# A change to a kernel

A Trainium2 kernel in raw Bass. Each change is traced through the code before it is run; then its result is given, and at the end why.

## The inputs

From the reference program:

~~~python
D_MODEL = 1024
BATCH = 1
SEQ = 1024
DEPTH = 2
DEC_BATCH = 1
DEC_SEQ = 64
PAST_LEN = 512
CHUNK = 64
HEAD_DIM = 64
SB_WIDTH = D_MODEL // 2
SB_HEADS = SB_WIDTH // HEAD_DIM
SGU_WIDTH = D_MODEL // 2
SGU_GROUPS = 8
SGU_GROUP_DIM = SGU_WIDTH // SGU_GROUPS
SGU_CHUNK = 128
QBLK = 128
IN_WIDTH = 3 * SB_WIDTH + 2 * SGU_WIDTH
MIX_WIDTH = SB_WIDTH + SGU_WIDTH
SSM_GROUP = 16
SSM_GROUPS = D_MODEL // SSM_GROUP
SSM_STATE = 64
STEP_MIN = 1e-3
STEP_MAX = 1e-1
_FFN_RAW = (8 * D_MODEL + 2) // 3
FFN_HIDDEN = ((_FFN_RAW + 255) // 256) * 256
N_AB = (DEPTH + 1) // 2
N_SSM = DEPTH // 2
RMS_EPS = 1e-6
kernel_name = 'stream_sb_gmlp_s5_step'
~~~

The reference program's inputs, by name, type and shape:

~~~text
x_prompt: float32 [1, 1024, 1024]
x_sample: float32 [1, 64, 1024]
cache_sb_k: float32 [1, 1, 512, 8, 64]
cache_sb_v: float32 [1, 1, 512, 8, 64]
state_ssm_re: float32 [1, 1, 64, 64]
state_ssm_im: float32 [1, 1, 64, 64]
norm_mix: float32 [2, 1024]
norm_ffn: float32 [2, 1024]
norm_final: float32 [1024]
ab_w_in: float32 [1, 1024, 2560]
sgu_w: float32 [1, 8, 128, 128]
sgu_b: float32 [1, 8, 128]
ab_w_out: float32 [1, 1024, 1024]
ssm_lam_re: float32 [1, 64, 64]
ssm_lam_im: float32 [1, 64, 64]
ssm_log_step: float32 [1, 64]
ssm_b_re: float32 [1, 64, 64, 16]
ssm_b_im: float32 [1, 64, 64, 16]
ssm_c_re: float32 [1, 64, 16, 64]
ssm_c_im: float32 [1, 64, 16, 64]
ssm_d: float32 [1, 1024]
ssm_w_glu: float32 [1, 1024, 2048]
ffn_w_gate: float32 [2, 1024, 2816]
ffn_w_up: float32 [2, 1024, 2816]
ffn_w_down: float32 [2, 2816, 1024]
~~~

## The kernel

This version passes the check below. Parts that the changes do not touch are left out, as marked.

~~~python
from contextlib import ExitStack
import concourse.bass as bass
from concourse import mybir
from concourse.alu_op_type import AluOpType as ALU
F32 = mybir.dt.float32
F32R = mybir.dt.float32r
ACT = mybir.ActivationFunctionType
P = 128
D = 1024
KD = D // P
SEQ, DEC = 1024, 64
T = SEQ + DEC
TILES = [(i * P, min(P, T - i * P)) for i in range((T + P - 1) // P)]
CHUNKS = [(0, 384), (384, 384), (768, 320)]
NC = len(CHUNKS)
HD = 64
HEADS = 8
SB = HEADS * HD
PAST = 512
QT, KT, VT, UT, GT = 0, 4, 8, 12, 16
# ... lines 21 to 27 left out
NCH = T // L
CW = (L + 1) * 16
# ... lines 30 to 47 left out
def build(nc, A, O):
    with ExitStack() as ctx:
        sems = {}
        def sem(name):
            if name not in sems:
                sems[name] = ctx.enter_context(nc.semaphore(name))
            return sems[name]
# ... lines 55 to 57 left out
        def plan(off, *specs):
            got = []
            for name, shape, dt in specs:
                n = 4
                for s in shape[1:]:
                    n *= s
                assert off + n <= SIZE, (name, off + n)
                got.append(nc.alloc_sbuf_tensor_at(name, shape, dt, offset=base + off))
                off += n
            return got + [off]
        ident, ones, cols, off = plan(0, ("ident", [P, P], F32), ("ones", [P, P], F32), ("cols", [P, 64], F32))
        off_a = off
        abuf, fbuf, rms, off = plan(off, ("abuf", [P, 2, 384], F32), ("fbuf", [P, 2, 384], F32), ("rms", [P, 2, 384], F32))
        raw, off_w = plan(off, ("raw", [P, 2, D], F32))
        whi, wlo, off_h = plan(off_w, ("whi", [P, 6, D], F32R), ("wlo", [P, 6, D], F32R))
        hhi, hlo, off_x = plan(off_h, ("hhi", [P, KD * T], F32R), ("hlo", [P, KD * T], F32R))
        x, off_g = plan(off_x, ("x", [P, KD * T], F32))
        gh, gl, off_end = plan(off_g, ("gh", [P, 4 * T], F32R), ("gl", [P, 4 * T], F32R))
        xin, nrow, _ = plan(off_g, ("xin", [P, 2, D], F32), ("nrow", [P, P], F32))
        zst, _ = plan(off_g, ("zst", [P, 2, T], F32))
        tokkv, oa = plan(off_a, ("tokkv", [P, 2, 9, P], F32))
        assert oa <= off_a + 3 * 3072
        zt, tok, wsr, wsT, bT, ug, mg, tri0, _ = plan(
            off_x, ("zt", [P, 2, T], F32), ("tok", [P, 2, 9, P], F32), ("wsr", [P, 8, P], F32), ("wsT", [P, 8, P], F32),
            ("bT", [P, 4, P], F32), ("ug", [P, 2, T], F32), ("mg", [P, 2, 384], F32), ("tri0", [P, P], F32))
        KCOL = T + 64 + PAST
        kS, qS, kst, oa = plan(
            off_x, ("kS", [P, 4, KCOL], F32R),
            ("qS", [P, 4, 2, T], F32R),
            ("kst", [P, T + PAST], F32))
# ... lines 88 to 93 stand in the diff
        assert oa <= off_h
        splo, _ = plan(off_raw, ("splo", [P, 4, 2, 512], F32R))
        eb, bo, co_, pb, _ = plan(off_x, ("eb", [P, 3, 8, NCH], F32), ("bo", [P, 8, 2, P], F32), ("co", [P, 8, 2, CW], F32),
                                  ("pb", [P, 2, GP, L], F32))
        assert _ <= off_g
        ct, bb, pc, sc, ek, par, pp, off_t, = plan(
            off_g + 2 * T * 4, ("ct", [P, 2, GP, 16], F32), ("bb", [P, 2, GP, 16], F32), ("pc", [P, 2, GP, L + 1], F32),
            ("sc", [P, 20, GP], F32), ("ek", [P, 2, GP, 7], F32), ("par", [P, 5, GP], F32), ("pp", [P, 4, GP], F32))
        t1, t2, _ = plan(off_t, ("t1", [P, 8 * CW], F32), ("t2", [P, 8 * CW], F32))
        assert _ <= off_end
        lt, craw, lstep, _ = plan(off_t, ("lt", [P, 5, P], F32), ("craw", [P, 2, 8, 64], F32), ("lstep", [P, 2], F32))
# ... lines 105 to 107 left out
        br, bt, zb1, oa = plan(off_w, ("br", [P, 4, 2, P], F32), ("bt", [P, 4, 2, P], F32), ("zb1", [P, T], F32))
        assert oa <= off_w + 4 * D * 4
        tm, kt, p4, _ = plan(off_w + 6 * D * 4, ("tm", [P, 2, 8, P], F32), ("kt", [P, 8, P], F32), ("p4", [P, 4, GP], F32))
        u, ca, sh, oa = plan(off_h, ("u", [P, 2, 8, NCH], F32), ("ca", [P, 3, 4, 2, CW], F32), ("sh", [P, 2, 2, 4, NCH], F32))
        assert oa <= off_h + KD * T * 4
        yp, _ = plan(off_h + KD * T * 4, ("yp", [P, KD * T], F32))
        e3, xx, v1, v2, v3, w1, w2, yy, zb0, oa = plan(
# ... lines 115 to 117 left out
        assert oa <= off_g
        zb = [zb0, zb1]
        v1, v2, v3, w1, w2 = v1[:], v2[:], v3[:], w1[:], w2[:]
        hp, _ = plan(off_g, ("hp", [P, KD * T], F32))
        fin, fout, _ = plan(off_w - 2 * D * 4 - 3072, ("fin", [P, 4, GP], F32), ("fout", [P, 4, P], F32))
        sq, _ = plan(off_g, ("sq", [P, 6, 384], F32))
        ssum, _ = plan(off_end, ("ssum", [P, NC, 384], F32))
        yf, _ = plan(off_h, ("yf", [P, KD * T], F32))
        yo, _ = plan(off_g, ("yo", [P, 2, D], F32))
        ps = ctx.enter_context(nc.psum_tensor("ps", [P, 8, 512], F32))
        zT = nc.dram_tensor("zT", [IN_TILES * P, T], F32).ap()
        kcT = nc.dram_tensor("kcT", [SB, PAST], F32).ap()
# ... lines 130 to 140 left out
        dneg = rms[:, 1, 0:P]
# ... lines 142 to 154 left out
        def load_slab(sp, t, src, i=None, b=0):
# ... lines 156 to 161 left out
        def slab_hi(act, t, left=None, count=0, i=None, b=0, per=0):
# ... lines 163 to 165 left out
            act.activation(whi[:, slot(t), :], raw[:, t % 2, :], ACT.Copy).then_inc(sem("w_hi"), 1)
        def slab_lo(pool, t, i=None, b=0):
            pool.wait_ge(sem("w_hi"), step(t + 1, i, b))
            pool.tensor_tensor(wlo[:, slot(t), :], raw[:, t % 2, :], whi[:, slot(t), :].bitcast(F32),
                               ALU.subtract).then_inc(sem("w_lo"), 1)
# ... lines 171 to 175 left out
        def eight(pe, out, s, c, ready=None):
            s0, n = CHUNKS[c]
            for k in range(KD):
                if ready:
                    ready(c, k)
                o = k * T + s0
                mm = three(pe, out[:, 0:n], s, k * P, hhi[:, o:o + n], hlo[:, o:o + n], k == 0, k == KD - 1)
            return mm
        def acc(v):
            return ps[:, 4 + v % 4, :]
        def pe_single(pe, t, i=None, b=0, ready=None):
            pe.wait_ge(sem("w_lo"), step(t + 1, i, b))
            for c in range(NC):
                v = NC * t + c
                if v >= 4:
                    pe.wait_ge(sem("acc_used"), step(v - 3, i, NC * b))
                eight(pe, acc(v), slot(t), c, ready).then_inc(sem("acc_ready"), 1)
        def pe_pair(pe, t, v0, i=None, b=0, per=0, ready=None):
            pe.wait_ge(sem("w_lo"), step(t + 2, i, b))
            for c in range(NC):
# ... lines 196 to 198 left out
                if ready:
                    s0, n = CHUNKS[c]
                    for k in range(KD):
                        ready(c, k)
                        o = k * T + s0
# ... lines 204 to 239 left out
        def add_square(pool, k, c, f):
# ... lines 241 to 247 left out
            pool.tensor_tensor(ssum[:, c, 0:n], ssum[:, c, 0:n], sqbuf(k, a)[:, 0:n], ALU.add).then_inc(sem("n_add"), 1)
# ... lines 249 to 261 left out
        def x_in(eng, c):
            last = (3, 6, 9)[c]
            eng.wait_ge(sem("xt_a"), last)
            eng.wait_ge(sem("xt_v"), last)
        def norm_act(act, k, split):
# ... lines 267 to 276 left out
            def his(c, tiles=range(KD)):
                s, n = CHUNKS[c]
                for f in tiles:
                    e = c * KD + f
                    act.wait_ge(sem("n_f"), n_units(k, e + 1))
                    act.activation(hhi[:, f * T + s:f * T + s + n], fbuf[:, e % 2, 0:n], ACT.Copy).then_inc(sem("n_hi"), 1)
# ... lines 283 to 317 left out
        def norm_pool(pool, k):
            for c, (s, n) in enumerate(CHUNKS):
                for f in range(KD):
# ... lines 321 to 323 left out
                    pool.tensor_tensor(hlo[:, o:o + n], fbuf[:, e % 2, 0:n], hhi[:, o:o + n].bitcast(F32),
                                       ALU.subtract).then_inc(sem("n_lo"), 1)
        def h_ready(k):
            return lambda eng: (lambda c, f: eng.wait_ge(sem("n_lo"), n_split(k, KD * c + f + 1)))
# ... lines 328 to 336 left out
        def ffn_sp(sp, f, skip=0):
# ... lines 338 to 354 left out
        def ffn_act(act, f, start_sem, start_count):
# ... lines 356 to 379 left out
            for c in range(NC):
                for m in range(KD):
                    act.wait_ge(sem("acc_used"), f.acc + (PARTS - 1) * KD * NC + c * KD + m + 1)
                    square(act, f.norm + 1, c, m)
                    if f.l == 1:
                        o, n = m * T + CHUNKS[c][0], CHUNKS[c][1]
                        act.activation(yf[:, o:o + n], x[:, o:o + n], ACT.Identity, scale=cols[:, 32 + m:33 + m]).then_inc(sem("yg"), 1)
        def ffn_pool(pool, f):
            def lo(v0, half, i=None):
                for c, (s, n) in enumerate(CHUNKS):
# ... lines 390 to 392 left out
                    pool.tensor_tensor(gl[:, bass.ds(o, n)], fbuf[:, v % 2, 0:n], gh[:, bass.ds(o, n)].bitcast(F32),
                                       ALU.subtract).then_inc(sem("hid_lo"), 1)
# ... lines 395 to 412 left out
        def ffn_pe(pe, f):
            def down(t, v0, h0, i=None, buf=None):
                buf = (i % 2) * (2 * T) if buf is None else buf
                pe.wait_ge(sem("w_lo"), step(t + 2, i, 6))
                for c, (s, n) in enumerate(CHUNKS):
                    pe.wait_ge(sem("hid_lo"), step(h0 + c + 1, i, 6))
                    for m in range(KD):
                        v = v0 + c * KD + m
                        pe.wait_ge(sem("acc_used"), step(v - 3, i, KD * NC))
# ... lines 422 to 437 left out
        def ffn_dve(dve, f):
# ... lines 439 to 449 left out
            def residual(v0, i=None):
                for c, (s, n) in enumerate(CHUNKS):
                    for m in range(KD):
# ... lines 453 to 455 left out
                        dve.tensor_tensor(xo, acc(v)[:, 0:n], xo, ALU.add).then_inc(sem("acc_used"), 1)
# ... lines 457 to 469 left out
        def tp_taken(eng, u):
            if u < TP_V:
                eng.wait_ge(sem("tp_used_v"), u + 1)
            else:
                eng.wait_ge(sem("tp_used_a"), u + 1 - TP_V)
        def kv_pe(pe, m, i=None, t=0):
            pe.wait_ge(sem("acc_used"), step(NC * (KT + m + 1), i, NC * 4))
# ... lines 477 to 481 left out
        def kv_act(act, m):
# ... lines 483 to 488 left out
            act.activation(tokkv[0:DEC, m % 2, 8, :], ps[0:DEC, 2, 256:384], ACT.Copy).then_inc(sem("kv_used"), 1)
# ... lines 490 to 495 left out
        def tr_sp(sp):
# ... lines 497 to 499 left out
            for j in range(4):
                for a in range(2):
                    sp.dma_start(bT[64 * a:64 * a + 64, j, :], A["sgu_b"][0, 2 * j + a:2 * j + a + 1, :].to_broadcast([64, P])
                                 ).then_inc(sem("bT_loaded"), 16)
            for n in range(8, 17):
# ... lines 505 to 520 left out
                if n >= 9:
                    m = n - 1
                    tp_taken(sp, tp_no[(m, 0 if 8 <= m < 12 else 2)])
                    cs = slice((m % 4) * P, (m % 4 + 1) * P)
# ... lines 525 to 533 left out
        def tok_free(eng, n):
            if n >= 10:
                eng.wait_ge(sem(f"tok_out{n % 2}"), 16 * ((n - 8) // 2))
            if n >= 14:
                eng.wait_ge(sem("mix_mm"), NC * (n - 13))
        def tr_pe(pe):
            pe.wait_ge(sem("ws_loaded"), 16)
            pe.wait_ge(sem("acc_used"), NC * IN_TILES)
            for g in range(8):
                mm = pe.transpose(ps[:, 6 + g // 4, (g % 4) * P:(g % 4 + 1) * P], wsr[:, g, :], ident[:])
            mm.then_inc(sem("ws_mm"), 1)
            for u, (n, b) in enumerate(tp_units):
# ... lines 546 to 549 left out
                for r in range(4 if 8 <= n < 12 else 3):
                    if 8 <= n < 12:
                        mm = pe.transpose(ps[:, u % 6, r * P:(r + 1) * P], zt[:, n % 2, r * P:(r + 1) * P], ident[:])
                    else:
                        s, w = TILES[3 * b + r]
                        mm = pe.transpose(ps[0:w, u % 6, r * P:(r + 1) * P], zt[:, n % 2, s:s + w], ident[:])
# ... lines 556 to 558 left out
        def gate_pe(pe, j):
            tp_taken(pe, tp_no[(12 + j, 2)])
            pe.wait_ge(sem("ws_t"), 8)
            for c in range(NC):
# ... lines 563 to 565 left out
                for r in range(3):
                    w = TILES[3 * c + r][1]
                    for a in range(2):
                        mm = pe.matmul(ps[64 * a:64 * a + 64, 6 + s % 2, r * P:r * P + w],
                                       tok[0:w, (12 + j) % 2, 3 * c + r, 64 * a:64 * a + 64], wsT[0:w, 2 * j + a, 0:w],
                                       start=True, stop=True, skip_group_check=True)
                mm.then_inc(sem("mix_mm"), 1)
        def tr_dve(dve):
            for u, (n, b) in enumerate(tp_units[:TP_V]):
# ... lines 575 to 582 left out
                else:
                    dve.tensor_copy(tok[0:DEC, n % 2, 8, :], ps[0:DEC, u % 6, 256:384]).then_inc(sem("tp_part"), 1)
                    dve.wait_ge(sem("tp_part"), sum(1 for m, bb in tp_units[:u + 1] if bb == 2))
# ... lines 586 to 591 left out
            for s in range(4 * NC):
                j, c = divmod(s, NC)
                s0, n = CHUNKS[c]
# ... lines 595 to 597 left out
                for r in range(3):
                    w = TILES[3 * c + r][1]
                    ins = dve.tensor_tensor(mg[:, s % 2, r * P:r * P + w], ps[:, 6 + s % 2, r * P:r * P + w], bT[:, j, 0:w], ALU.add)
# ... lines 601 to 604 left out
                dve.tensor_tensor(mg[:, s % 2, 0:n], mg[:, s % 2, 0:n], ug[:, j % 2, s0:s0 + n], ALU.mult).then_inc(sem("mix_f"), 1)
        def tr_act(act):
            for j in range(4):
# ... lines 608 to 622 left out
                for c in range(NC):
                    s = NC * j + c
                    s0, w = CHUNKS[c]
                    act.wait_ge(sem("mix_f"), 2 * s + 2)
                    o = (4 + j) * T + s0
                    act.activation(hhi[:, o:o + w], mg[:, s % 2, 0:w], ACT.Copy).then_inc(sem("mix_hi"), 1)
        def tr_pool(pool):
# ... lines 630 to 638 left out
            for s in range(4 * NC):
                j, c = divmod(s, NC)
                s0, w = CHUNKS[c]
                o = (4 + j) * T + s0
                pool.wait_ge(sem("mix_hi"), s + 1)
                pool.tensor_tensor(hlo[:, o:o + w], mg[:, s % 2, 0:w], hhi[:, o:o + w].bitcast(F32), ALU.subtract).then_inc(sem("mix_lo"), 1)
        units = []
        for pr in range(HEADS // 2):
            for q0, w, blocks in ((0, 512, range(3, -1, -1)), (512, 512, range(7, -1, -1)), (SEQ, DEC, range(4, -1, -1))):
                blocks = list(blocks)
                for b in blocks:
                    if q0 < SEQ:
                        off = max(0, b * P - q0)
                        units.append(dict(pr=pr, q0=q0, off=off, w=w - off, kc=b * P, vb=b, diag=b * P >= q0))
                    else:
                        units.append(dict(pr=pr, q0=q0, off=0, w=w, kc=SEQ if b == 4 else T + 64 + b * P,
                                          vb=8 if b == 4 else 9 + b, diag=b == 4))
                    units[-1].update(first=b == blocks[0], last=b == blocks[-1], total=w)
        NU = len(units)
        PAIR_U = NU // (HEADS // 2)
# ... lines 659 to 668 stand in the diff
            else:
                eng.wait_ge(sem("u_rest"), i + 1 - group_no[i])
        def k_load(sp, g):
            kr = slice((KT * P + g * HD), (KT * P + g * HD + HD))
            for a in range(2):
                sp.dma_start(kst[64 * a:64 * a + 64, 0:T], zT[kr, :]).then_inc(sem("k_loaded"), 16)
                sp.dma_start(kst[64 * a:64 * a + 64, T:T + PAST], kcT[g * HD:g * HD + HD, :]).then_inc(sem("k_loaded"), 16)
        def q_load(sp, g):
            for a in range(2):
                sp.dma_start(qst[64 * a:64 * a + 64, :], zT[g * HD:g * HD + HD, :]).then_inc(sem("q_loaded"), 16)
        def at_sp(sp):
            sp.wait_ge(sem("mix_lo"), 4 * NC)
            sp.wait_ge(sem("tok_out0"), 16 * 4)
# ... lines 682 to 688 stand in the diff
                    k_load(sp, g)
                    sp.wait_ge(sem("q_lo"), 2 * g)
                    q_load(sp, g)
                if g % 2 == 0:
                    pr = g // 2
                    if pr >= 2:
                        sp.wait_ge(sem("u_pv"), PAIR_U * (pr - 1))
                    cs = slice(pr * P, pr * P + P)
# ... lines 697 to 699 left out
            sp.wait_ge(sem("u_z"), NU)
            sp.dma_start(x[:], xs).then_inc(sem("x_back"), 16)
            sp.wait_ge(sem("u_pv"), NU)
        def at_pool_make(pool):
# ... lines 704 to 709 left out
            pool.memset(kS[:, :, T:T + 64].bitcast(F32), 0.0).then_inc(sem("pool"), 1)
            pool.memset(dneg, 0.0).then_inc(sem("pool"), 1)
# ... lines 712 to 714 left out
            pool.affine_select(out=dneg, in_=dneg, compare_op=ALU.is_gt, fill=NEG, base=0, pattern=[[1, P]],
                               channel_multiplier=-1).then_inc(sem("pool"), 1)
            pool.affine_select(out=esp[:, 0, 0, 0:P], in_=esp[:, 0, 0, 0:P], compare_op=ALU.is_ge, fill=0.0, base=0,
                               pattern=[[-1, P]], channel_multiplier=1).then_inc(sem("pool"), 1)
            pool.affine_select(out=esp[:, 0, 1, 0:P], in_=esp[:, 0, 1, 0:P], compare_op=ALU.is_gt, fill=0.0, base=0,
                               pattern=[[1, P]], channel_multiplier=-1).then_inc(sem("pool"), 1)
# ... lines 721 to 730 stand in the diff
                    act.wait_ge(sem("k_loaded"), 64 * (g + 1))
                    act.activation(kS[:, g % 4, 0:T], kst[:, 0:T], ACT.Copy).then_inc(sem("k_hi"), 1)
                    act.activation(kS[:, g % 4, T + 64:KCOL], kst[:, T:T + PAST], ACT.Copy).then_inc(sem("k_hi"), 1)
                else:
                    act.wait_ge(sem("q_loaded"), 32 * (g + 1))
                    for v in range(2):
                        act.activation(qS[:, g % 4, v, :], qst[:], ACT.Copy).then_inc(sem("q_hi"), 1)
            for g in range(2):
                for s in range(2):
                    prepare(g, s)
            for i in range(-LEAD, NU + 2):
                if 0 <= i < NU:
                    act.wait_ge(sem("u_t"), i + 1)
                    tb = tz[:, i % 4, :, 0:units[i]["w"]]
                    act.activation(tb, tb, ACT.Exp).then_inc(sem("u_w"), 1)
                if i >= 2 and units[i - 2]["last"]:
                    u, g = units[i - 2], group_no[i - 2]
                    act.wait_ge(sem("u_pv"), i - 1)
                    o = u["pr"] * T + u["q0"]
                    act.activation(hhi[:, o:o + u["total"]], ps[:, 6 + g % 2, 0:u["total"]], ACT.Copy).then_inc(sem("o_hi"), 1)
                n = i + LEAD
# ... lines 752 to 758 stand in the diff
                    act.wait_ge(sem("u_e"), 3 * n + 1)
                    act.activation(e, e, ACT.Exp, scale=-1.0).then_inc(sem("u_e"), 1)
                    act.wait_ge(sem("u_e"), 3 * n + 2)
# ... lines 762 to 783 stand in the diff
                    tb = tz[:, i % 4, :, 0:w]
                    dve.wait_ge(sem("u_tri"), i + 1)
                    dve.tensor_tensor(tb, tb, ps[:, 4:6, u["off"]:u["off"] + w], ALU.subtract).then_inc(sem("u_t"), 1)
                c = i + LEAD
                if c < NU:
                    u, w = units[c], units[c]["w"]
                    tb = tz[:, c % 4, :, 0:w]
                    dve.wait_ge(sem("u_z"), c + 1)
# ... lines 792 to 803 stand in the diff
                    e = esp[:, n % 4, :, 0:w]
                    dve.wait_ge(sem("u_e"), 3 * n + 3)
                    dve.scalar_tensor_tensor(e, tz[:, n % 4, :, 0:w], 0.0, e, ALU.max, ALU.add).then_inc(sem("u_sp"), 1)
                if 0 <= n < NU:
                    dve.wait_ge(sem("u_sp"), n + 1)
                    if n >= 2:
                        sums_used(dve, n - 2)
                    w = units[n]["w"]
                    dve.tensor_copy(sphi[:, n % 2, :, 0:w], esp[:, n % 4, :, 0:w]).then_inc(sem("u_sphi"), 1)
                if i >= 2 and units[i - 2]["last"]:
                    u, g = units[i - 2], group_no[i - 2]
                    dve.wait_ge(sem("o_hi"), g + 1)
# ... lines 816 to 824 stand in the diff
                    w = units[n]["w"]
# ... lines 826 to 836 stand in the diff
                h = 2 * (u["pr"] % 2)
                for a in range(2):
# ... lines 839 to 844 stand in the diff
                u, w = units[i], units[i]["w"]
                for a in range(2):
                    out = ps[:, 4 + a, u["off"]:u["off"] + w]
                    for j, r in enumerate((sphi[:, i % 2, a, 0:w], splo[:, i % 4, a, 0:w])):
                        mm = pe.matmul(out, mat[:], r, start=mat is tri and u["first"] and j == 0, stop=True, skip_group_check=True)
                return mm
            def values(i):
                u, g = units[i], group_no[i]
                pe.wait_ge(sem("u_w"), i + 1)
                if u["first"] and g >= 2:
                    pe.wait_ge(sem("o_lo"), g - 1)
                if pair_start(i):
                    pe.wait_ge(sem("v_loaded"), 48 * (u["pr"] + 1))
                for a in range(2):
                    out = ps[64 * a:64 * a + 64, 6 + g % 2, u["off"]:u["off"] + u["w"]]
# ... lines 860 to 866 stand in the diff
                    pe.wait_ge(sem("u_splo"), i + 1)
                    if units[i]["first"] and i:
                        pe.wait_ge(sem("u_t"), i)
                    sums(i, tri).then_inc(sem("u_tri"), 1)
                if i + LEAD < NU:
                    scores(i + LEAD)
                if i >= 1:
                    values(i - 1)
                if 0 <= i < NU and not units[i]["last"]:
# ... lines 876 to 887 left out
        def prep_pe(pe):
            pe.wait_ge(sem("par_loaded"), 16 * 4)
            pe.wait_ge(sem("step_spread"), 1)
            for n in range(5):
                mm = pe.transpose(ps[:, 4, 64 + n * GP:64 + (n + 1) * GP], lt[0:GP, n, :], ident[0:GP, 0:GP])
            mm.then_inc(sem("par_mm"), 1)
            pe.wait_ge(sem("c_loaded"), 32)
            for q in range(4):
                if q == 3:
                    pe.wait_ge(sem("ct_made"), 2)
                for t in range(4):
                    mm = pe.transpose(ps[0:64, 5 + q % 3, t * P:(t + 1) * P], craw[:, q // 2, 4 * (q % 2) + t, :], ident[:])
                mm.then_inc(sem("c_mm"), 1)
        def prep_dve_in(dve):
            dve.wait_ge(sem("step_loaded"), 16)
            dve.tensor_copy(lt[0:GP, 0, :].rearrange("j (a p) -> j a p", a=2), lstep[0:GP, :].unsqueeze(2).to_broadcast([GP, 2, 64])
# ... lines 904 to 912 left out
        def prep_act_scalars(act, part):
# ... lines 914 to 916 left out
            elif part == 1:
                act.wait_ge(sem("pd_exp"), 1)
                act.activation(S_mag, S_lrs, ACT.Exp).then_inc(sem("pa"), 1)
                act.activation(S_r8, S_lrs, ACT.Exp, scale=float(L)).then_inc(sem("pa"), 1)
# ... lines 921 to 924 left out
        def prep_dve_scalars(dve):
# ... lines 926 to 931 left out
            def cmul(outr, outi, ar, ai, br, bi, t1, t2):
                tt(t1, ar, br, ALU.mult)
                tt(t2, ai, bi, ALU.mult)
                tt(outr, t1, t2, ALU.subtract)
                tt(t1, ar, bi, ALU.mult)
                tt(t2, ai, br, ALU.mult)
                tt(outi, t1, t2, ALU.add)
# ... lines 939 to 943 left out
            own(dve.tensor_scalar(S_k, S_ang, 1.0 / TWO_PI, MAGIC, ALU.mult, ALU.add))
            own(dve.tensor_scalar(S_k, S_k, MAGIC, None, ALU.subtract))
            own(dve.scalar_tensor_tensor(S_r, S_k, -TURN[0], S_ang, ALU.mult, ALU.add))
            own(dve.scalar_tensor_tensor(S_r, S_k, -TURN[1], S_r, ALU.mult, ALU.add))
            own(dve.scalar_tensor_tensor(S_r, S_k, -TURN[2], S_r, ALU.mult, ALU.add))
            own(dve.tensor_scalar(S_r, S_r, 3.1415925, -3.1415925, ALU.min, ALU.max))
            own(dve.scalar_tensor_tensor(S_rc, S_r, -1.0, S_r, ALU.mult, ALU.max))
            dve.tensor_scalar(S_rc, S_rc, -1.0, TWO_PI / 4, ALU.mult, ALU.add).then_inc(sem("pd_ang"), 1)
# ... lines 952 to 956 left out
            for k in (1, 2, 4):
                b = [pc[:, r, :, k:k + 1].to_broadcast([P, GP, k]) for r in range(2)]
# ... lines 959 to 965 left out
            tt(S_a, S_a, S_b, ALU.add)
            own(dve.reciprocal(S_a, S_a))
            own(dve.tensor_scalar(S_nr, pc[:, 0, :, 1], 1.0, None, ALU.subtract))
            tt(S_b, S_nr, lr, ALU.mult)
            tt(S_c, pc[:, 1, :, 1], li, ALU.mult)
            tt(S_b, S_b, S_c, ALU.add)
# ... lines 972 to 974 left out
            tt(S_b, S_b, S_c, ALU.subtract)
# ... lines 976 to 978 left out
            co = [v.unsqueeze(2).to_broadcast([P, GP, 16]) for v in (S_cor, S_coi)]
# ... lines 980 to 982 left out
            tt(v1, v1, v2, ALU.subtract)
            tt(v2, bb[:, 0], co[1], ALU.mult)
            tt(v3, bb[:, 1], co[0], ALU.mult)
            tt(bb[:, 1], v2, v3, ALU.add)
# ... lines 987 to 1001 left out
        def unit(dve, own, re, im, a, b):
            own(dve.tensor_tensor(a, re, re, ALU.mult))
            own(dve.tensor_tensor(b, im, im, ALU.mult))
            own(dve.tensor_tensor(a, a, b, ALU.add))
            own(dve.tensor_scalar(a, a, -0.5, 1.5, ALU.mult, ALU.add))
# ... lines 1007 to 1009 left out
        def prep_dve_block(dve, n):
# ... lines 1011 to 1020 left out
            if kind == 0:
                own(dve.memset(eb[:, 0, :, 0:1], 1.0))
                own(dve.memset(eb[:, 1, :, 0:1], 0.0))
                for m in range(7):
                    k = 1 << m
                    er_, ei_ = eb[:, 0, :, 0:k], eb[:, 1, :, 0:k]
                    br_, bi_ = (ek[:, r, j0:j0 + 8, m:m + 1].to_broadcast([P, 8, k]) for r in range(2))
# ... lines 1028 to 1030 left out
                    tt(eb[:, 0, :, k:2 * k], v1, v2, ALU.subtract)
# ... lines 1032 to 1041 left out
            elif kind == 1:
# ... lines 1043 to 1052 left out
                dve.tensor_tensor(o_[1], v1, v2, ALU.add).then_inc(sem("prep_made"), 1)
# ... lines 1054 to 1078 left out
        def s5_sp(sp):
            for c, (s, n) in enumerate(CHUNKS):
                sp.wait_ge(sem("acc_used"), ACC_FF1 - KD * (2 - c))
# ... lines 1082 to 1138 left out
        def s5_pe(pe):
            def first(f):
# ... lines 1141 to 1160 left out
                for q in range(2):
                    for j in range(4):
                        n = 4 * q + j
                        for a in range(2):
                            mm = pe.matmul(ps[64 * a:64 * a + 64, 4 + n // 3, (n % 3) * NCH:(n % 3 + 1) * NCH],
                                           bt[:, j, q, 64 * a:64 * a + 64], u[:, f % 2, 2 * j + a, :], start=True, stop=True,
                                           skip_group_check=True)
# ... lines 1168 to 1193 left out
        def s5_act(act):
            def first(f):
# ... lines 1196 to 1204 left out
                for b in range(3):
                    n = 3 if b < 2 else 2
                    act.activation(xx[:, 3 * b * NCH:(3 * b + n) * NCH], ps[:, 4 + b, 0:n * NCH], ACT.Copy).then_inc(sem("e_X"), 1)
            def second(f):
# ... lines 1209 to 1211 left out
                for b in range(4):
                    act.activation(yy[:, f % 2].rearrange("p (h l a) n -> p a h l n", l=2, a=2)[:, b // 2, b % 2],
                                   ps[:, b, 0:2 * NCH].rearrange("p (l n) -> p l n", l=2), ACT.Copy).then_inc(sem("e_Y"), 1)
# ... lines 1215 to 1231 left out
        def s5_dve(dve):
# ... lines 1233 to 1248 left out
            def scan(f):
# ... lines 1250 to 1267 left out
                dve.tensor_tensor(v2, v2, v3, ALU.add).then_inc(sem("s_rot"), 1)
# ... lines 1269 to 1271 left out
                for q, v in enumerate((v1, v2)):
# ... lines 1273 to 1278 left out
                    dve.tensor_copy(o[:, :, P:P + 1], p4[:, q, 4 * f:4 * f + 4].unsqueeze(2)).then_inc(sem("s_sh"), 1)
                dve.wait_ge(sem("s_sh"), 2 * f + 2)
            def second(f):
                dve.wait_ge(sem(f"z_loaded{f % 2}"), 16 * (f // 2 + 1))
                dve.scalar_tensor_tensor(yp[:, f * T:(f + 1) * T].rearrange("p (n s) -> p s n", s=L),
                                         hp[:, f * T:(f + 1) * T].rearrange("p (s n) -> p s n", s=L), cols[:, 40 + f:41 + f],
                                         zb[f % 2][:].rearrange("p (s n) -> p s n", s=L), ALU.mult, ALU.add).then_inc(sem("y_f"), 1)
# ... lines 1286 to 1294 left out
        def y_split_act(act):
            for c, (s, n) in enumerate(CHUNKS):
                for f in range(KD):
                    o = f * T + s
                    act.wait_ge(sem("y_g"), NF)
                    act.activation(hhi[:, o:o + n], yp[:, o:o + n], ACT.Copy).then_inc(sem("ys_hi"), 1)
        def y_split_lo(eng, odd):
            for c, (s, n) in enumerate(CHUNKS):
                for f in range(odd, KD, 2):
                    o = f * T + s
                    eng.wait_ge(sem("ys_hi"), c * KD + f + 1)
# ... lines 1306 to 1333 left out
        def glu_dve(dve):
            dve.wait_ge(sem("x_back"), 32)
            for q in range(KD):
                for c, (s, n) in enumerate(CHUNKS):
# ... lines 1338 to 1345 left out
                    dve.tensor_tensor(xo, xo, fbuf[:, v % 2, 0:n], ALU.add).then_inc(sem("glu_res"), 1)
        def out_pe(pe):
            for tt, (s, n) in enumerate(TILES):
                c, o = tt // 3, s - CHUNKS[tt // 3][0]
                pe.wait_ge(sem("n_add"), n_adds(4, (KD - 1) * (c + 1)))
                mm = pe.matmul(ps[0:n, 0, tt:tt + 1], ssum[:, c, o:o + n], ones[:, 0:1], start=True, stop=True, skip_group_check=True)
            mm.then_inc(sem("y_sum"), 1)
            for tt, (s, n) in enumerate(TILES):
                pe.wait_ge(sem("yg"), KD * (tt // 3 + 1))
                for b in range(2):
                    if tt >= 2:
                        pe.wait_ge(sem(("yo_v", "yo_a")[b]), tt - 1)
                    for f in range(4):
                        o = (4 * b + f) * T + s
                        mm = pe.transpose(ps[0:n, 4 + (2 * tt + b) % 4, f * P:(f + 1) * P], yf[:, o:o + n], ident[:])
                    mm.then_inc(sem("yo_mm"), 1)
        RT = ((P, slice(0, 8)), (DEC, slice(8, 9)))
        def out_root(act):
            act.wait_ge(sem("y_sum"), 1)
            for n, q in RT:
                act.activation(rms[0:n, 0, q], ps[0:n, 0, q], ACT.Sqrt, bias=epsb[0:n, 0:1], scale=1.0 / D).then_inc(sem("y_root"), 1)
# ... lines 1367 to 1370 left out
        def out_take(eng, b, scaled):
            eng.wait_ge(sem("y_factor"), 2)
            for tt, (s, n) in enumerate(TILES):
                eng.wait_ge(sem("yo_mm"), 2 * tt + b + 1)
                if tt >= 2:
                    eng.wait_ge(sem(f"y_out{tt % 2}"), 16 * (tt // 2))
# ... lines 1377 to 1424 left out
        def _(pool):
            pool.memset(ident[:], 0.0).then_inc(sem("pool"), 1)
# ... lines 1427 to 1429 left out
            pool.affine_select(out=ident[:], in_=ident[:], compare_op=ALU.not_equal, fill=1.0, base=0, pattern=[[-1, P]],
                               channel_multiplier=1).then_inc(sem("ident_made"), 1)
# ... lines 1432 to 1434 left out
            def store(t, i=None, b=0):
                pool.wait_ge(sem("acc_used"), step(NC * (t + 1), i, NC * b))
                r = step(t * P, i, b * P)
                pool.dma_start(zT[bass.ds(r, P), :] if i is not None else zT[r:r + P, :], zst[:, t % 2, :]
# ... lines 1439 to 1473 left out
        def _(act):
            for tt, (s, n) in enumerate(TILES):
                act.wait_ge(sem("xt_mm"), 2 * tt + 2)
                act.activation(x3[:, 4:8, s:s + n], ps[:, (2 * tt + 1) % 4, :].rearrange("p (f n) -> p f n", f=4)[:, :, 0:n], ACT.Copy
# ... lines 1478 to 1482 left out
            for t in range(IN_TILES):
                if t + 2 < IN_TILES:
                    slab_hi(act, t + 2, "acc_ready" if t >= 2 else None, NC * (t - 1))
                if t < 3:
                    prep_act_scalars(act, t)
                if t >= 2:
                    act.wait_ge(sem(f"z_stored{t % 2}"), 16 * (t // 2))
                if 0 <= t - 2 - KT < 8:
                    act.wait_ge(sem("kv_mm"), t - 1 - KT)
# ... lines 1492 to 1498 stand in the diff
            at_act(act)
            act.wait_ge(sem("o_lo"), GROUPS)
            for t in range(-2, 8):
                slab_hi(act, SLAB_OUT + t + 2, "acc_ready" if t >= 2 else None, ACC_OUT + NC * (t - 1))
                if t >= 1:
                    for c in range(NC):
                        act.wait_ge(sem("acc_used"), ACC_OUT + NC * (t - 1) + c + 1)
                        square(act, 1, c, t - 1)
            for c in range(NC):
                act.wait_ge(sem("acc_used"), ACC_FF0 - NC + c + 1)
# ... lines 1509 to 1519 left out
            out_take(act, 1, lambda o, i, r: act.activation(o, i, ACT.Identity, scale=r))
        @block.vector
        def _(dve):
# ... lines 1523 to 1526 left out
                dve.tensor_copy(x3[:, 0:4, s:s + n], ps[:, (2 * tt) % 4, :].rearrange("p (f n) -> p f n", f=4)[:, :, 0:n]
                                ).then_inc(sem("xt_v"), 1)
            dve.wait_ge(sem("cols_made"), 1)
            prep_dve_in(dve)
            norm_dve(dve, 0, 0)
            prep_dve_scalars(dve)
            dve.wait_ge(sem("x_out"), 16)
# ... lines 1534 to 1540 stand in the diff
                for c, (s, n) in enumerate(CHUNKS):
                    v = ACC_OUT + m * NC + c
                    dve.wait_ge(sem("acc_ready"), v + 1)
                    xo = x[:, m * T + s:m * T + s + n]
                    dve.tensor_tensor(xo, acc(v)[:, 0:n], xo, ALU.add).then_inc(sem("acc_used"), 1)
            norm_dve(dve, 1, 16)
# ... lines 1547 to 1556 left out
        def _(pe):
            pe.wait_ge(sem("ident_made"), 1)
            pe.wait_ge(sem("n_loaded"), 16 * 6)
            pe.transpose(ps[:, 4, 0:48], nrow[0:48, :], ident[0:48, 0:48]).then_inc(sem("cols_mm"), 1)
            for tt, (s, n) in enumerate(TILES):
                pe.wait_ge(sem(f"x_loaded{tt % 2}"), 16 * (tt // 2 + 1))
                for b in range(2):
                    if tt >= 2:
                        pe.wait_ge(sem(("xt_v", "xt_a")[b]), tt - 1)
                    for f in range(4):
                        mm = pe.transpose(ps[:, (2 * tt + b) % 4, f * P:f * P + n], xin[0:n, tt % 2, (4 * b + f) * P:(4 * b + f + 1) * P],
                                          ident[0:n, 0:n])
# ... lines 1569 to 1584 left out
            with pe.Fori(0, 2) as i:
                for t in range(5, 9):
                    pe_single(pe, t, i, 4)
                    kv_pe(pe, t - 1 - KT, i)
# ... lines 1589 to 1624 left out
~~~

## The check

Each version is built for the chip and then run in the instruction-level simulator with its race detector on. The run must end, and the outputs must be finite and agree with the reference within bounds. A version can fail by a data race, a semaphore race, a deadlock, NaN or inf, wrong values, a read of memory that it has not written, or a refusal by the build. The simulator fills memory that was never written with NaN and refuses most reads of bytes that still belong to an earlier tile.

## Change 1, to the kernel above

~~~diff
--- before.py
+++ after.py
@@ -88,6 +88,8 @@
         assert oa <= off_end
         tri, comp, qst, oa = plan(off_a, ("tri", [P, P], F32R), ("comp", [P, P], F32R), ("qst", [P, T], F32))
         assert oa <= off_a + 2 * 3072
+        identr, dnegr, oa = plan(off_a + 2 * 3072, ("identr", [P, P], F32R), ("dnegr", [P, P], F32R))
+        assert oa <= off_a + 2 * 3072 + 1536
         off_raw = off_w - 2 * D * 4
         esp, tz, sphi, vv, oa = plan(off_raw, ("esp", [P, 4, 2, 512], F32), ("tz", [P, 4, 2, 512], F32),
                                      ("sphi", [P, 2, 2, 512], F32R), ("vv", [P, 2, 13, P], F32))
@@ -659,10 +661,7 @@
         GROUPS = sum(v["last"] for v in units)
         LEAD = 3
         group_no = {i: sum(v["last"] for v in units[:i]) for i in range(NU)}
-        diags = [sum(v["diag"] for v in units[:i]) for i in range(NU + 1)]
         prep_at = {PAIR_U * (g // 2 - 1) + 4 * (g % 2) + 2 * s + 3: (g, s) for g in range(2, HEADS) for s in range(2)}
-        def copied(i):
-            return i + 1 + diags[i + 1]
         def sums_used(eng, i):
             if units[i]["last"]:
                 eng.wait_ge(sem("u_tri"), i + 1)
@@ -682,7 +681,7 @@
             sp.wait_ge(sem("kv_out0"), 32 * 4)
             sp.wait_ge(sem("tok_out1"), 16 * 4)
             sp.wait_ge(sem("kv_out1"), 32 * 4)
-            sp.wait_ge(sem("at_made"), 2)
+            sp.wait_ge(sem("at_made"), 4)
             for g in range(HEADS):
                 if g:
                     sp.wait_ge(sem("k_lo"), 2 * g)
@@ -721,10 +720,13 @@
             pool.wait_ge(sem("pool"), POOL0 + 9)
             pool.tensor_copy(tri[:], esp[:, 0, 0, 0:P]).then_inc(sem("at_made"), 1)
             pool.tensor_copy(comp[:], esp[:, 0, 1, 0:P]).then_inc(sem("at_made"), 1)
+            pool.wait_ge(sem("ident_made"), 1)
+            pool.tensor_copy(identr[:], ident[:]).then_inc(sem("at_made"), 1)
+            pool.tensor_copy(dnegr[:], dneg).then_inc(sem("at_made"), 1)
         def pair_start(i):
             return i < NU and i % PAIR_U == 0
         def at_act(act):
-            act.wait_ge(sem("at_made"), 2)
+            act.wait_ge(sem("at_made"), 4)
             nc.scalar.preload_act_table_set("natural_log_exp_and_others")
             def prepare(g, s):
                 if s == 0:
@@ -752,7 +754,7 @@
                 if n < NU:
                     w = units[n]["w"]
                     e = esp[:, n % 4, :, 0:w]
-                    act.wait_ge(sem("u_c"), copied(n))
+                    act.wait_ge(sem("u_c"), n + 1)
                     if n >= 4:
                         sums_used(act, n - 4)
                     act.activation(e, tz[:, n % 4, :, 0:w], ACT.Abs).then_inc(sem("u_e"), 1)
@@ -762,22 +764,19 @@
                     act.activation(e, e, ACT.Ln, bias=1.0).then_inc(sem("u_e"), 1)
                 if i in prep_at:
                     prepare(*prep_at[i])
+        def k_low(eng, g, v):
+            d0, s0, n = ((0, 0, T), (T + 64, T, PAST))[v]
+            kl = kS[64:P, g % 4, d0:d0 + n]
+            eng.tensor_tensor(kl, kst[64:P, s0:s0 + n], kl.bitcast(F32), ALU.subtract).then_inc(sem("k_lo"), 1)
+        def q_low(eng, g, v):
+            r = slice(64, P) if v == 0 else slice(0, 64)
+            ql = qS[r, g % 4, v, :]
+            eng.tensor_tensor(ql, qst[r, :], ql.bitcast(F32), ALU.subtract).then_inc(sem("q_lo"), 1)
         def at_dve(dve):
-            def prepare(g, s):
-                if s == 0:
-                    dve.wait_ge(sem("k_hi"), 2 * g + 2)
-                    for d0, s0, n in ((0, 0, T), (T + 64, T, PAST)):
-                        kl = kS[64:P, g % 4, d0:d0 + n]
-                        dve.tensor_tensor(kl, kst[64:P, s0:s0 + n], kl.bitcast(F32), ALU.subtract).then_inc(sem("k_lo"), 1)
-                else:
-                    dve.wait_ge(sem("q_hi"), 2 * g + 2)
-                    for v in range(2):
-                        r = slice(64, P) if v == 0 else slice(0, 64)
-                        ql = qS[r, g % 4, v, :]
-                        dve.tensor_tensor(ql, qst[r, :], ql.bitcast(F32), ALU.subtract).then_inc(sem("q_lo"), 1)
             for g in range(2):
-                for s in range(2):
-                    prepare(g, s)
+                dve.wait_ge(sem("k_hi"), 2 * g + 2)
+                k_low(dve, g, 0)
+                k_low(dve, g, 1)
             for i in range(-LEAD, NU + 2):
                 if 0 <= i < NU:
                     u, w = units[i], units[i]["w"]
@@ -792,12 +791,7 @@
                     if c >= 4:
                         dve.wait_ge(sem("u_pv"), c - 3)
                     b = 2 * (c % 2)
-                    dve.tensor_scalar(tb, ps[:, b:b + 2, 0:w], HD ** -0.5, None, ALU.mult).then_inc(sem("u_c"), 1)
-                    if u["diag"]:
-                        dve.wait_ge(sem("u_c"), c + 1 + diags[c])
-                        dw = min(P, w)
-                        tb = tz[:, c % 4, :, 0:dw]
-                        dve.tensor_tensor(tb, tb, dneg[:, 0:dw].unsqueeze(1).to_broadcast([P, 2, dw]), ALU.add).then_inc(sem("u_c"), 1)
+                    dve.tensor_copy(tb, ps[:, b:b + 2, 0:w]).then_inc(sem("u_c"), 1)
                 n = i + 2
                 if 0 <= n < NU:
                     w = units[n]["w"]
@@ -816,9 +810,13 @@
                     o, m = u["pr"] * T + u["q0"], u["total"]
                     dve.tensor_tensor(hlo[:, o:o + m], ps[:, 6 + g % 2, 0:m], hhi[:, o:o + m].bitcast(F32), ALU.subtract
                                       ).then_inc(sem("o_lo"), 1)
-                if i - 1 in prep_at:
-                    prepare(*prep_at[i - 1])
         def at_pool(pool):
+            for g in range(2):
+                pool.wait_ge(sem("q_hi"), 2 * g + 2)
+                q_low(pool, g, 0)
+                pool.wait_ge(sem("q_lo"), 2 * g + 1)
+                q_low(pool, g, 1)
+                pool.wait_ge(sem("q_lo"), 2 * g + 2)
             for i in range(-LEAD, NU):
                 n = i + 2
                 if 0 <= n < NU:
@@ -826,11 +824,23 @@
                     pool.wait_ge(sem("u_sphi"), n + 1)
                     pool.tensor_tensor(splo[:, n % 4, :, 0:w], esp[:, n % 4, :, 0:w], sphi[:, n % 2, :, 0:w].bitcast(F32),
                                        ALU.subtract).then_inc(sem("u_splo"), 1)
+                for v in range(2):
+                    if i - 1 - v in prep_at:
+                        g, s = prep_at[i - 1 - v]
+                        pool.wait_ge(sem("u_splo"), n + 1)
+                        if s == 0:
+                            pool.wait_ge(sem("k_hi"), 2 * g + 2)
+                            k_low(pool, g, v)
+                            pool.wait_ge(sem("k_lo"), 2 * g + v + 1)
+                        else:
+                            pool.wait_ge(sem("q_hi"), 2 * g + 2)
+                            q_low(pool, g, v)
+                            pool.wait_ge(sem("q_lo"), 2 * g + v + 1)
         def at_pe(pe):
             def scores(i):
                 u = units[i]
                 if i >= 2:
-                    pe.wait_ge(sem("u_c"), copied(i - 2))
+                    pe.wait_ge(sem("u_c"), i - 1)
                 if pair_start(i):
                     pe.wait_ge(sem("k_lo"), 4 * (u["pr"] + 1))
                     pe.wait_ge(sem("q_lo"), 4 * (u["pr"] + 1))
@@ -839,6 +849,9 @@
                     q = u["q0"] + u["off"]
                     out = ps[:, 2 * (i % 2) + a, 0:u["w"]]
                     pe.matmul(out, kS[:, h + a, u["kc"]:u["kc"] + P], qS[:, h + a, 0, q:q + u["w"]], start=True, stop=False)
+                    if u["diag"]:
+                        dw = min(P, u["w"])
+                        pe.matmul(out[:, 0:dw], identr[:], dnegr[:, 0:dw], start=False, stop=False, skip_group_check=True)
                     mm = pe.matmul(out, kS[:, h + a, u["kc"]:u["kc"] + P], qS[:, h + a, 1, q:q + u["w"]], start=False, stop=True)
                 mm.then_inc(sem("u_z"), 1)
             def sums(i, mat):
@@ -860,7 +873,7 @@
                     mm = pe.matmul(out, vv[:, u["pr"] % 2, u["vb"], 64 * a:64 * a + 64], tz[:, i % 4, a, 0:u["w"]],
                                    start=u["first"], stop=True, skip_group_check=True)
                 mm.then_inc(sem("u_pv"), 1)
-            pe.wait_ge(sem("at_made"), 2)
+            pe.wait_ge(sem("at_made"), 4)
             pe.wait_ge(sem("mix_f"), 8 * NC)
             for i in range(-LEAD, NU + 1):
                 if 0 <= i < NU:
@@ -1492,7 +1505,10 @@
                 for c, (s, n) in enumerate(CHUNKS):
                     v = NC * t + c
                     act.wait_ge(sem("acc_ready"), v + 1)
-                    act.activation(zst[:, t % 2, s:s + n], acc(v)[:, 0:n], ACT.Copy).then_inc(sem("acc_used"), 1)
+                    if t < KT:
+                        act.activation(zst[:, t % 2, s:s + n], acc(v)[:, 0:n], ACT.Identity, scale=HD ** -0.5).then_inc(sem("acc_used"), 1)
+                    else:
+                        act.activation(zst[:, t % 2, s:s + n], acc(v)[:, 0:n], ACT.Copy).then_inc(sem("acc_used"), 1)
                 if 0 <= t - 1 - KT < 8:
                     kv_act(act, t - 1 - KT)
             tr_act(act)
@@ -1534,7 +1550,7 @@
             for n in range(12):
                 prep_dve_block(dve, n)
             tr_dve(dve)
-            dve.wait_ge(sem("at_made"), 2)
+            dve.wait_ge(sem("at_made"), 4)
             at_dve(dve)
             dve.wait_ge(sem("x_back"), 16)
             for m in range(KD):
~~~

### Trace

1. The hunks in order.
- Plan: `identr` and `dnegr` (F32R, 512 bytes each) at `off_a + 6144`.
- Unit tables: `diags` and `copied` go.
- SP, act, PE and vector wait for `at_made` 4.
- `at_pool_make`: a wait on `ident_made`, then two copies.
- Act: `u_c` wait becomes `n + 1`.
- New `k_low` and `q_low`. DVE keeps only `k_low` for groups 0 and 1; its in-loop prepares go.
- DVE: the scaling and the mask add become one `tensor_copy`.
- Pool: `q_low` for g 0 and 1 up front, all later lows inside its loop.
- PE scores: `u_c` wait `i - 1`, and a mask matmul on diagonal units.
- Input act: tiles `t < KT` stored with scale 0.125.

2. Space. `abuf`, `fbuf` and `rms` take 3072 bytes each, so `rms` starts at `off_a + 6144`. The new pair covers 6144 to 7168, inside `rms[:, 0]` (6144 to 7680). `dneg = rms[:, 1, 0:P]` starts at 7680. `tri`, `comp` and `qst` end at 512 + 512 + 4352 = 5376. No live attention buffer overlaps, and both asserts hold.

3. Is a tenant still in those bytes? `tokkv` spans 9216 bytes; its slot 1 (4608 to 9216) holds both the new pair and `dneg`. Pool already clears `dneg` in that slot, and writes `tri` in slot 0. The waits in front of the memset are in left-out lines 704 to 709; the new copies come later on the same queue. They write other bytes of the slot. Whatever those lines wait for cannot be read here, but the printed code shows no earlier tenant of `rms[:, 0]` apart from norm and `tokkv`. Later norm writes to `rms` follow out-projection results, which PE issues after its last score matmul.

4. Sources of the copies. `ident` is completed by the `ident_made` increment, and Pool waits for 1. `dneg` is finished by an `affine_select`; the wait `POOL0 + 9` before the `tri` copy covers the setup increments. `at_made` gets four increments, all from Pool. PE waits for 4 before `scores`, so both operands exist. They are F32R written by an engine copy, as `tri` is.

5. Does the mask land in the right place? `identr.T @ dnegr` is `dnegr`: partition is key, column is query, which is the orientation of the old add. The old add covered `tz[..., 0:dw]` at the front of the unit; now it is `out[:, 0:dw]`, the same columns. For unit 0 (b = 3, off 384) w = 128 and dw = 128. For unit 3 (b = 0), w = 512 and dw = 128. For the decode diagonal w = 64, dw = 64; partitions 64 to 127 exceed every column and get NEG as before. NEG is finite in the passing version's use, though its value is unseen; a product with the identity's zeros stays zero while it is finite.

6. Accumulation bits. The first score matmul has `start=True` over `out[:, 0:w]`, one bank (2*(i%2)+a). The mask and the last matmul have `start=False`, so they add. Each bank holds one group, since a alternates the bank, and nothing clears bits between. The group is closed by `stop=True` on the last. The mask matmul is neither the first nor the one that increments `u_z`.

7. Scale. Rows 0 to 511 of `zT` are query tiles t = 0 to 3, and `KT` is 4. Times 0.125 is exact, and it precedes the hi/lo split. The printed readers of those rows are `q_load` only; `k_load` starts at `KT * P`. Either branch gives exactly one `acc_used`, so the counts stay. Identity with a scale from PSUM into fp32 SBUF is legal, and the Trainium skill page on ScalarE says filler functions are in every table set. Old form: 0.125*z + NEG; new form matches it.

8. `u_c` counts. One per unit now. Act for unit n needs n + 1; PE scores(i) reuse banks of unit i-2 and wait for (i-2)+1 = i-1. For i = 2 that is 1; for i = 67 it is 66. The printed users of `copied` are both replaced. DVE's copy has PSUM input and fp32 SBUF output, fine. `tz` slot c%4 still waits on `u_pv` c-3.

9. `k_lo` now has two incrementing engines: can Pool's early increments satisfy a wait meant for DVE's? DVE gives 1 to 4. Pool's first `k_low` is g = 2 and waits for `k_hi` 6, which needs `k_loaded` 192, which SP issues after `k_lo` 4. So all DVE increments precede Pool's. `q_lo` is Pool alone. Both streams are ordered.

10. Start-up by hand. SP loads k0, q0; act makes `k_hi` 2, `q_hi` 2; DVE gives `k_lo` 2, Pool `q_lo` 2; SP loads k1 then q1; then `k_lo` 4, `q_lo` 4. PE scores(0) waits for 4 and 4. Act's prepare order (0,0),(0,1),(1,0),(1,1) fits. DVE goes into its loop needing `u_z` 1, which depends only on Pool's start loop. No cycle.

11. Middle trips. PAIR_U = 4 + 8 + 5 = 17, NU = 68. `prep_at` keys: 3, 5, 7, 9, then 20, 22, 24, 26, then 37, 39, 41, 43. Pool does v = 0 at key+1 and v = 1 at key+2; keys are 2 apart, so one piece a trip. At i = 4 it writes `splo` of unit 6, then waits for `k_hi` 6 from act trip 3. Act trip 3 needs `u_t` 4, whose chain reaches Pool trip 1. At i = 5 `k_lo` reaches 6; SP loads k3, act trip 7 uses it. At i = 11 `q_lo` reaches 8; PE wants it at trip 14 for unit 17. SP's v load for pair 2 waits `u_pv` 17, ahead of k5, wanted by act trip 24: met.

12. Last trips. Key 43 gives Pool i = 44 and 45; n = 47 is below NU, so `u_splo` n+1 is reachable. PE's pair 3 scores start at trip 48 and wait for 16 and 16. Closed.

13. Overwrites. `kst` and `qst` reload for g wait for `k_lo` and `q_lo` 2g, now given by the engines that read them, after both act copies. Act's hi for g = 4 at trip 20 overwrites slot 0 of units up to 16; it has waited `u_t` 21, past PE's scores of those units. The `x` reload over `kS` and the front of `qS` waits `u_z` NU, behind PE's wait for 16. Pool's lows read and write the same partitions, and each waits for act's increment, so the Trainium skill's warning about Q7 cores not being ordered does not bite.

14. Weighing. No fault is met. The riskiest new access is the mask matmul's read of `identr` and `dnegr` in recycled `rms` bytes, closed by `pe.wait_ge(sem("at_made"), 4)`. Residual risk lies in unseen lines 704 to 709 and the value of NEG. The forecast is a pass.

Verdict before the run: it passes the check (chance of passing: 84 in 100).

### Result

The version passed the check. It also gave the right result on a Trainium2 chip.

## Why change 1 passed

A near version failed with a data race:

~~~text
PsumBankConflict: PSUM bank conflict (core 0): Activation READ(ps) and the earlier DVE READ(ps) both use PSUM bank 0, partitions 0-31, and nothing orders them: the earlier instruction is DVE instruction #568 and engine Activation is only synchronized with DVE instructions through #567.
Prior Instruction I-5292 : DVE TensorCopy wait:S[u_z]>=1 out=[dt.float32@tz_84_set:[[4096, 128], [512, 2], [1, 128]]] in=[dt.float32@ps_set:[[4096, 128], [512, 2], [1, 128]]]  update:S[u_c]++1
[cut]
~~~

From that version to this one:

~~~diff
--- before.py
+++ after.py
@@ -755,9 +755,8 @@
                     w = units[n]["w"]
                     e = esp[:, n % 4, :, 0:w]
-                    b = 2 * (n % 2)
-                    act.wait_ge(sem("u_z"), n + 1)
+                    act.wait_ge(sem("u_c"), n + 1)
                     if n >= 4:
                         sums_used(act, n - 4)
-                    act.activation(e, ps[:, b:b + 2, 0:w], ACT.Abs).then_inc(sem("u_e"), 1)
+                    act.activation(e, tz[:, n % 4, :, 0:w], ACT.Abs).then_inc(sem("u_e"), 1)
                     act.wait_ge(sem("u_e"), 3 * n + 1)
                     act.activation(e, e, ACT.Exp, scale=-1.0).then_inc(sem("u_e"), 1)
@@ -799,5 +798,4 @@
                     e = esp[:, n % 4, :, 0:w]
                     dve.wait_ge(sem("u_e"), 3 * n + 3)
-                    dve.wait_ge(sem("u_c"), n + 1)
                     dve.scalar_tensor_tensor(e, tz[:, n % 4, :, 0:w], 0.0, e, ALU.max, ALU.add).then_inc(sem("u_sp"), 1)
                 if 0 <= n < NU:
@@ -817,5 +815,7 @@
                 pool.wait_ge(sem("q_hi"), 2 * g + 2)
                 q_low(pool, g, 0)
+                pool.wait_ge(sem("q_lo"), 2 * g + 1)
                 q_low(pool, g, 1)
+                pool.wait_ge(sem("q_lo"), 2 * g + 2)
             for i in range(-LEAD, NU):
                 n = i + 2
@@ -828,10 +828,13 @@
                     if i - 1 - v in prep_at:
                         g, s = prep_at[i - 1 - v]
+                        pool.wait_ge(sem("u_splo"), n + 1)
                         if s == 0:
                             pool.wait_ge(sem("k_hi"), 2 * g + 2)
                             k_low(pool, g, v)
+                            pool.wait_ge(sem("k_lo"), 2 * g + v + 1)
                         else:
                             pool.wait_ge(sem("q_hi"), 2 * g + 2)
                             q_low(pool, g, v)
+                            pool.wait_ge(sem("q_lo"), 2 * g + v + 1)
         def at_pe(pe):
             def scores(i):
@@ -839,5 +842,4 @@
                 if i >= 2:
                     pe.wait_ge(sem("u_c"), i - 1)
-                    pe.wait_ge(sem("u_e"), 3 * i - 5)
                 if pair_start(i):
                     pe.wait_ge(sem("k_lo"), 4 * (u["pr"] + 1))
~~~

The easiest place to break is the pair of PSUM score banks. After a unit's `u_z`, DVE copies `ps[:, b:b + 2, 0:w]` into `tz`. If Act also reads those banks on `u_z` alone, nothing separates the two reads. The near version did that: `act.wait_ge(sem("u_z"), n + 1)` before an Abs of `ps[:, b:b + 2, 0:w]`. Its message names bank 0, an Activation READ and DVE's TensorCopy waiting for `u_z` 1, which is unit 0.

The deciding rule is in the message and in the Trainium skill's PSUM page: two engines may not access one bank and quadrant at once, two reads included.

Here `act.wait_ge(sem("u_c"), n + 1)` stands before an Abs whose input is `tz[:, n % 4, :, 0:w]`. Act has left the score banks, and the copy is complete before `tz` is read.

Two other waits become unnecessary. PE may refill a bank pair after `pe.wait_ge(sem("u_c"), i - 1)`: at i = 2 that is 1, the copy of unit 0, the last reader. The near version also needed `u_e` 3i - 5, which is 1 there, for Act's read. DVE's `u_e` 3n + 3 already implies `u_c` n + 1, because Act waited for it before its first step.

The mask matmul writes within the same score group, so PE's `u_c` wait before the group and the `u_z` increment on its last matmul cover it.

The trace in hindsight. The forecast was right. Step 8 decided it: it matched Act's `u_c` n + 1 and PE's i - 1 to one copy per unit. It never named a bank conflict between Act and DVE, and step 14 ranked the `identr` and `dnegr` read as riskiest instead.

Step 10 is false in "which depends only on Pool's start loop": `scores(0)` also waits for `k_lo` 4 from DVE, `mix_f` and `at_made`, and the lows need SP's loads and Act's copies. No cycle follows.

Step 13 gives the wrong reason for the Q7 cores: Act's increment orders Act's copy before a Pool low, not one Pool instruction against the next. The waits on `u_splo`, `k_lo` and `q_lo` around the Pool lows do that, and the second diff adds them.

Steps 3 and 14 rested on the left-out waits before the `dneg` memset, and step 5 guessed that NEG is finite. The simulator's pass shows no race over the reused bytes there; the chip run gave right values with this NEG.

To carry over. When a change alters which engines read a PSUM bank or which semaphore they wait on, list every reader of that bank and check that each pair on different engines is ordered, read against read included, and that the next writer waits for the last reader.
